# A change to a kernel

A Trainium2 kernel in raw Bass. Each change is traced through the code before it is run; then its result is given, and at the end why.

## The inputs

From the reference program:

~~~python
D_MODEL = 1024
BATCH = 1
SEQ = 512
DEPTH = 2
ATT_HEADS = 8
ATT_KV_GROUPS = 2
ATT_HPG = ATT_HEADS // ATT_KV_GROUPS
HEAD_DIM = 64
D_ATT = ATT_HEADS * HEAD_DIM
D_KV = ATT_KV_GROUPS * HEAD_DIM
N_BRANCH = 3
CMP_LEN = 32
CMP_STRIDE = 16
CMP_HIDDEN = 256
SLC_BLOCK = 64
SLC_TOPN = 16
WINDOW = 512
Q_BLOCK = 128
SEL_FORCE = 1.0e4
REL_BUCKETS = 32
REL_MAX_DIST = 128
GMLP_GROUPS = 4
GMLP_GROUP_DIM = 64
D_GMLP = GMLP_GROUPS * GMLP_GROUP_DIM
GMLP_CHUNK = 128
SSM_HEADS = 4
SSM_HEAD_DIM = 64
D_SSM = SSM_HEADS * SSM_HEAD_DIM
SSM_GROUPS = 2
SSM_STATE = 128
SSM_CONV = 4
SSM_CHUNK = 256
D_XBC = D_SSM + 2 * SSM_GROUPS * SSM_STATE
D_MIX = D_ATT + D_GMLP + D_SSM
D_ATT_IN = D_ATT + 6 * D_KV + ATT_HEADS * N_BRANCH
D_GMLP_IN = 2 * D_GMLP
D_SSM_IN = D_SSM + D_XBC + SSM_HEADS
D_IN = D_ATT_IN + D_GMLP_IN + D_SSM_IN
D_FF = 2816
N_SUB = 3
ALPHA = (2 * DEPTH) ** 0.25
BETA = (8 * DEPTH) ** -0.25
LN_EPS = 1e-5
_first_inputs = first_inputs
D_MIX_2 = D_MODEL
def setup_inputs(seed=0):
    out = dict(first_inputs(seed))
    for name, value in second_inputs(seed + 1).items():
        if name != "x":
            out[name + "_2"] = value
    return out
def setup_inputs(seed=0):
    import zlib
    import numpy as np
    out = dict(_drawn_inputs(seed))
    spreads = {}
    factors = {'dn_norm_g_2': 5.558, 'sc_norm_g_2': 3.063, 'norm2_g_2': 2.956, 'final_norm_g_2': 2.863}
    for name, (base, spread) in spreads.items():
        noise = np.random.default_rng([zlib.crc32(name.encode()), seed]).standard_normal(out[name].shape)
        drawn = base * np.exp(spread * noise) if base else spread * noise
        out[name] = __import__('jax').numpy.asarray(drawn.astype(out[name].dtype))
    for name, factor in factors.items():
        out[name] = (out[name] * factor).astype(out[name].dtype)
    return out
~~~

## The kernel

This version passes the check below. Parts that the changes do not touch are left out, as marked.

~~~python
import math
from collections import namedtuple
from contextlib import ExitStack, contextmanager
import numpy as np
import concourse.bass as bass
from concourse import mybir
F32 = mybir.dt.float32
F32R = mybir.dt.float32r
ALU = mybir.AluOpType
ACT = mybir.ActivationFunctionType
AX = mybir.AxisListType
P = 128
T = 512
TT = T // P
D = 1024
DT = D // P
# ... lines 17 to 22 left out
HEADS, GROUPS, HD = 8, 2, 64
HPG = HEADS // GROUPS
KV = GROUPS * HD
N_BRANCH = 3
CMP_LEN, CMP_STRIDE, CMP_HID = 32, 16, 256
N_CMP = (T - CMP_LEN) // CMP_STRIDE + 1
# ... lines 29 to 36 left out
D_SSM, SH, SG, NSTATE, SCONV = 256, 4, 2, 128, 4
# ... lines 38 to 46 left out
SCW, SCCONV = 512, 3
SCT = SCW // P
W2_COLS = 4 * DW + 2 * DH + 3 * SCW
LEVELS = 7
# ... lines 51 to 86 left out
    def half_pe(self, pe, M, half, S=None):
# ... lines 88 to 108 left out
    return nc.inline_tensor(np.ascontiguousarray(value, np.float32), name=name).ap()
# ... lines 110 to 114 left out
def product(pe, out, stationary, moving, first, last):
    (sh, sl), (mh, ml) = stationary, moving
    pe.matmul(out, sh, mh, start=first, stop=False, skip_group_check=True)
    pe.matmul(out, sh, ml, start=False, stop=False, skip_group_check=True)
    return pe.matmul(out, sl, mh, start=False, stop=last, skip_group_check=True)
# ... lines 120 to 132 left out
def setup(nc, M, I, ahead, hid):
# ... lines 134 to 137 left out
    with stage(nc, "setup", "consts tri_landed onehot x_landed rel_landed mask_row turned copied tape_ready tape_copied "
# ... lines 139 to 145 left out
        ada, part = sb("ada_chunks", 4, DT, T), sb("ada_part", 3, T)
# ... lines 147 to 278 left out
        def _(dve):
# ... lines 280 to 307 left out
            def low(d):
                dve.wait_ge(S.h_high, d + 1)
                low_part(dve, M.h_low[:, d, :], h[:, d % 4, :], M.h_high[:, d, :]).then_inc(S.h_ready, 1)
# ... lines 311 to 336 left out
ADA_K, ADA_PARTS = 2, 3
class Ada:
    def __init__(self, M, I, columns, finished):
        self.columns, self.finished = columns, finished
        self.M, self.I, self.pieces = M, I, len(columns) * (DT // ADA_K)
# ... lines 342 to 346 left out
    def sum(self, dve, S, n):
        chunk, k = n // (DT // ADA_K), ADA_K * (n % (DT // ADA_K))
        part = self.part[:, chunk % ADA_PARTS, :]
# ... lines 350 to 375 left out
        for part, l, s in self.finished:
# ... lines 377 to 380 left out
        M = self.M
        link = chain(dve, S.mod_chain)
        dve.wait_ge(S.ada_column, len(self.columns))
        for part, l, s, at in self.places()[0]:
# ... lines 385 to 411 left out
        for part, l, s, at in self.places()[0]:
# ... lines 413 to 428 left out
def carry_low(dve, S, M):
    i = TT - 2
    low_part(dve, half_tile(M, M.h_low, i, 1), half_bank(M, i, 1), half_tile(M, M.h_high, i, 1)).then_inc(S.carry_low, 1)
    dve.wait_ge(S.carry_high, 1)
    i = TT - 1
    low_part(dve, half_tile(M, M.h_low, i, 1), half_bank(M, i, 1), half_tile(M, M.h_high, i, 1)).then_inc(S.carry_low, 1)
class Down:
    SLOTS = 4
    def __init__(self, nc, memory, tag, M, I, boundary, w_down, raw, rows_high, rows_low, following, gate=None, gate_there=False, extra=0, vec=None):
        sb = tensors(nc, memory, tag + "_")
        self.following, self.gate_there, self.extra = following, gate_there, extra
        self.nc, self.M, self.I, self.boundary = nc, M, I, boundary
        self.rows = w_down.rearrange("(f p) n -> f p n", p=P)
        self.n = self.rows.shape[0]
        self.raw, self.high, self.low = raw, rows_high, rows_low
# ... lines 444 to 458 left out
        M, I, b = self.M, self.I, self.boundary
# ... lines 460 to 469 left out
    def load_rows(self, sp, S, f):
        if f >= self.raws:
            sp.wait_ge(S.rows_split, f - self.raws + 1)
        sp.dma_start(self.raw[f % self.raws], self.rows[f]).then_inc(self.landed(f)[0], 16)
# ... lines 474 to 480 left out
    def high_act(self, act, S, f):
# ... lines 482 to 485 left out
        if f >= self.SLOTS:
            act.wait_ge(S.down_done, f - self.SLOTS + 1)
# ... lines 488 to 490 left out
    def products(self, pe, i, f, act_parts, columns=range(2)):
        tokens = slice(i * P, (i + 1) * P)
        high, low = act_parts
# ... lines 494 to 518 left out
    def turn_pe(self, pe, S, i):
        if self.boundary.kind == "final":
            return
        if self.filled.get(i):
            pe.wait_ge(S.h_low, 1)
            keep_running(pe, self.M, 0, self.filled[i])
        if i == TT - 1:
            pe.wait_ge(S.next_low, 1)
            pe.wait_ge(S.h_low, 2)
# ... lines 528 to 536 left out
    def square_act(self, act, S, i, column, bias=None):
        M = self.M
# ... lines 539 to 544 left out
        M = self.M
# ... lines 546 to 552 left out
        M, kind = self.M, self.boundary.kind
# ... lines 554 to 574 left out
        M = self.M
# ... lines 576 to 587 left out
    def high_norm(self, act, S, i):
        M = self.M
        act.wait_ge(S.turned, i + 1)
        if i == TT - 1:
            act.copy(half_tile(M, M.h_high, i, 0), half_bank(M, i, 0)).then_inc(S.h_high, 1)
        else:
            act.copy(M.h_high[:, :, i * P:(i + 1) * P], M.ps[:, 2 * i:2 * i + 2, :].rearrange("p c (d n) -> p (c d) n", n=P)
                     ).then_inc(S.h_high, 1)
    def low_norm(self, dve, S, i):
        M = self.M
        tokens = slice(i * P, (i + 1) * P)
        dve.wait_ge(S.h_high, i + 1)
        if i >= TT - 2:
            return low_part(dve, half_tile(M, M.h_low, i, 0), half_bank(M, i, 0), half_tile(M, M.h_high, i, 0)).then_inc(S.h_low, 1)
        low_part(dve, M.h_low[:, :, tokens], M.ps[:, 2 * i:2 * i + 2, :].rearrange("p c (d n) -> p (c d) n", n=P),
                 M.h_high[:, :, tokens]).then_inc(S.h_low, 1)
# ... lines 604 to 619 left out
        M = self.M
# ... lines 621 to 636 left out
        M, kind = self.M, self.boundary.kind
# ... lines 638 to 680 left out
        M = self.M
# ... lines 682 to 719 left out
        self.M, self.I, self.layer, self.sub = M, I, layer, sub
# ... lines 721 to 725 left out
        x, M = self.M.xr[:, i, :], self.M
# ... lines 727 to 742 left out
def ffn(nc, M, I, tag, w_gate, w_up, w_down, boundary, mine, ahead=None, ada=None, residual=None, hid=None, carried=True):
# ... lines 744 to 746 left out
    with ExitStack() as memory, stage(nc, tag, signals, mine) as (block, S):
# ... lines 748 to 750 left out
        sil, rows = sb("sil", 2, T), sb("rows", 3, D)
        w_high, w_low = sr("w_high", 2, 2 * D), sr("w_low", 2, 2 * D)
# ... lines 753 to 801 left out
        def _(pe):
            for f in range(FT):
                s = f % 2
                high, low = view(w_high, s), view(w_low, s)
# ... lines 806 to 842 left out
        def _(act):
            def split(f):
# ... lines 845 to 847 left out
                act.copy(w_high[:, f % 2], M.raw[:, f % 2]).then_inc(S.wide_high, 1)
# ... lines 849 to 863 left out
            for ks in first_pieces:
                act.copy(view(w_high, 0)[:, 1, ks], view(M.raw, 0)[:, 1, ks]).then_inc(S.first_high, 1)
# ... lines 866 to 878 left out
        def _(dve):
            def split(f):
                dve.wait_ge(S.wide_high, f)
                low_part(dve, w_low[:, f % 2], M.raw[:, f % 2], w_high[:, f % 2]).then_inc(S.wide_split, 1)
# ... lines 883 to 899 left out
            for n, ks in enumerate(first_pieces):
                dve.wait_ge(S.first_high, n + 1)
                low_part(dve, view(w_low, 0)[:, 1, ks], view(M.raw, 0)[:, 1, ks], view(w_high, 0)[:, 1, ks]).then_inc(S.first_split, 1)
# ... lines 903 to 930 left out
def load_chunk(sp, M, landed, pieces, c):
    slot = M.raw[:, c % 2].rearrange("p (k n) -> p k n", k=DT)
    for cols, src in pieces[c]:
        sp.dma_start(slot[:, :, cols], src).then_inc(landed[c % 2], 16)
# ... lines 935 to 937 left out
class Chunks:
# ... lines 939 to 941 left out
        self.M, self.pieces, self.landed = M, pieces, landed
        self.raw = M.raw[:].rearrange("p s (k n) -> p s k n", k=DT)
        self.high, self.low = (rounded(nc, memory, tag + "_")(name, 2, DT, self.WIDTH) for name in ("w_high", "w_low"))
        self.width = [max(cols.stop for cols, _ in p) for p in pieces]
        self.landings = [16 * sum(len(pieces[j]) for j in range(c % 2, c + 1, 2)) for c in range(len(pieces))]
    def load_all(self, sp, S, first, ahead):
        for c in range(first, len(self.pieces)):
            if c == 2:
                sp.wait_ge(S.first_split, len(self.FIRST))
            else:
                sp.wait_ge(S.w_split, c - 2)
            load_chunk(sp, self.M, self.landed, self.pieces, c)
        if ahead is not None:
            sp.wait_ge(S.w_split, len(self.pieces) - 1)
# ... lines 956 to 961 left out
    def first_low(self, dve, S):
        carry_low(dve, S, self.M)
        for n, ks in enumerate(self.FIRST):
            dve.wait_ge(S.first_high, n + 1)
            low_part(dve, self.low[:, 0, ks, P:2 * P], self.raw[:, 0, ks, P:2 * P], self.high[:, 0, ks, P:2 * P]).then_inc(S.first_split, 1)
    def round_high(self, act, S, c):
        act.wait_ge(self.landed[c % 2], self.landings[c])
        cols = slice(0, self.width[c])
        act.copy(self.high[:, c % 2, :, cols], self.raw[:, c % 2, :, cols]).then_inc(S.w_high, 1)
    def round_low(self, dve, S, c):
        dve.wait_ge(S.w_high, c)
        cols = slice(0, self.width[c])
        low_part(dve, self.low[:, c % 2, :, cols], self.raw[:, c % 2, :, cols], self.high[:, c % 2, :, cols]).then_inc(S.w_split, 1)
    def parts(self, c, k, cols):
        return self.high[:, c % 2, k, cols], self.low[:, c % 2, k, cols]
def project(nc, M, I, tag, chunks, tiles, others=(), mine=None, ahead=None, dve_steps=None, act_steps=None, residual=None, pe_steps=None,
# ... lines 978 to 984 left out
    with ExitStack() as memory, stage(nc, tag, signals, mine) as (block, S):
# ... lines 986 to 1013 left out
        def _(pe):
            for n, (c, cols, i, _, _) in enumerate(tiles):
                if pe_steps and n in pe_steps:
                    pe_steps[n](pe, S)
                if c and tiles[n - 1][0] != c:
                    pe.wait_ge(S.w_split, c)
# ... lines 1020 to 1033 left out
                mm.then_inc(S.product, 1)
        @block.scalar
        def _(act):
            W.first_high(act, S)
            W.round_high(act, S, 1)
            for n, (c, _, i, engine, evacuate) in enumerate(tiles):
                if engine == "act":
                    act.wait_ge(S.product, n + 1)
                    evacuate(act, M.ps[:, n % banks, :], i).then_inc(S.act_evacuated, 1)
                if act_steps and n in act_steps:
                    act_steps[n](act, S)
                if n == last_tile[c] and c + 2 < len(chunks):
                    act.wait_ge(S.product, n + 1)
                    W.round_high(act, S, c + 2)
        @block.vector
        def _(dve):
# ... lines 1050 to 1052 left out
            for n, (c, _, i, engine, evacuate) in enumerate(tiles):
                if engine == "dve":
                    dve.wait_ge(S.product, n + 1)
                    evacuate(dve, M.ps[:, n % banks, :], i).then_inc(S.dve_evacuated, 1)
# ... lines 1057 to 1078 left out
def mixer1_tiles(A, order):
# ... lines 1080 to 1083 left out
    def blocks(j, g):
        def evacuate(dve, ps, i):
            for parity in range(2):
                half = ps[HD * parity:HD * (parity + 1)]
                ins = dve.tensor_copy(A.blk[HD * parity:HD * (parity + 1), j, :, g, 0:N_CMP], bass.AP(
                    tensor=half.tensor, offset=half.offset + parity,
                    ap=[list(half.ap[0]), [2, CMP_LEN // 2], [CMP_STRIDE, N_CMP]]))
            return ins
# ... lines 1092 to 1153 left out
PAIRS = CMP_LEN // 2
def compression_load(sp, M, landed, cmp_w1, n):
    slot = M.raw[:, n % 2].rearrange("p (m n) -> p m n", m=PAIRS // 2)
    src = cmp_w1[n % 2].rearrange("(m p) n -> p m n", p=P)[:, PAIRS // 2 * (n // 2):PAIRS // 2 * (n // 2 + 1), :]
    sp.dma_start(slot, src).then_inc(landed[n % 2], 16)
# ... lines 1159 to 1178 left out
def mixer1_attend(nc, M, A, I, l, mine, ahead):
# ... lines 1180 to 1185 left out
    ended = lambda half: [n for n, _, end in plan[half] if end == DT]
# ... lines 1187 to 1193 left out
    with ExitStack() as memory, stage(nc, f"attn_{l}", signals, mine) as (block, S):
# ... lines 1195 to 1211 left out
        def _(sp):
            for c in range(2, len(chunks)):
                if c == 2:
                    sp.wait_ge(S.first_split, DT)
                else:
                    sp.wait_ge(S.w_split, split_count(c - 2))
                load_chunk(sp, M, mine.landed, chunks, c)
            sp.wait_ge(S.w_split, split_count(len(chunks) - 1))
# ... lines 1220 to 1224 left out
        def _(pe):
            def scores(m):
# ... lines 1227 to 1230 left out
                for g in range(GROUPS):
                    rows = slice(HD * g, HD * (g + 1))
# ... lines 1233 to 1263 left out
            def dense(half):
                for n, begin, end in (plan[half] if half < 2 * N else []):
                    c, cols, i, _, _ = tiles[n]
                    if begin == 0 and n and tiles[n - 1][0] != c:
                        pe.wait_ge(S.w_split, split_count(c))
                    if begin == 0 and n >= 2:
                        pe.wait_ge(done[engine_of[n - 2]], evacuated(n - 2))
                    for k in range(begin, end):
                        if n == 0:
                            pe.wait_ge(S.first_split, k + 1)
                        w = W.parts(c, k, cols)
                        if i is None:
                            mm = product(pe, M.ps[:, 6 + n % 2, :], w, (M.h_high[:, k, :], M.h_low[:, k, :]), k == 0, k == DT - 1)
                        else:
                            tokens = slice(i * P, (i + 1) * P)
                            mm = product(pe, M.ps[:, 6 + n % 2, 0:cols.stop - cols.start],
                                         (M.h_high[:, k, tokens], M.h_low[:, k, tokens]), w, k == 0, k == DT - 1)
                    if end == DT:
                        mm.then_inc(S.product, 1)
# ... lines 1283 to 1329 left out
        def evacuate(engine, e, half):
            for n in (ended(half - 1) if 1 <= half <= 2 * N else []):
                if engine_of[n] == engine:
                    e.wait_ge(S.product, n + 1)
                    if n == first_silz:
                        e.wait_ge(S.convolved, XT)
                    tiles[n][4](e, M.ps[:, 6 + n % 2, :], tiles[n][2]).then_inc(done[engine], 1)
# ... lines 1337 to 1347 left out
        def _(act):
# ... lines 1349 to 1363 left out
            def dense(half):
                evacuate("act", act, half)
                for c, q in next_pieces(half):
                    high, _, raw = piece(c, q)
                    act.wait_ge(S.product, last_tile[c - 2] + 1)
                    act.wait_ge(W.landed[c % 2], W.landings[c])
                    act.copy(high, raw).then_inc(S.w_high, 1)
# ... lines 1371 to 1406 left out
        def _(dve):
# ... lines 1408 to 1448 left out
            def dense(half):
                evacuate("dve", dve, half)
                for c, q in next_pieces(half):
                    high, low, raw = piece(c, q)
                    dve.wait_ge(S.w_high, split_count(c) - PIECES + q + 1)
                    low_part(dve, low, raw, high).then_inc(S.w_split, 1)
# ... lines 1455 to 1496 left out
            def steps(half):
# ... lines 1498 to 1505 left out
            dve.memset(A.blk[:, :, :, :, N_CMP:], 0.0).then_inc(S.cleared, 1)
            for k in range(DT):
                dve.wait_ge(S.first_high, k + 1)
                low_part(dve, W.low[:, 0, k], W.raw[:, 0, k], W.high[:, 0, k]).then_inc(S.first_split, 1)
# ... lines 1510 to 1554 left out
def compression_products(pe, M, A, h, q):
    both, half = GROUPS * CMP_LEN, PAIRS // 2
    for j in range(2):
        slot = M.raw[:, j].rearrange("p (m n) -> p m n", m=half)
        mm = pe.matmul(M.ps[both * j:both * (j + 1), 6, 0:CMP_HID], A.blk[:, j, half * h + q].rearrange("p g n -> p (g n)"),
                       slot[:, q, :], start=(h == 0 and q == 0), stop=(h == 1 and q == half - 1), skip_group_check=True)
    return mm
def mixer1_rest(nc, M, A, I, l, mine, ahead):
# ... lines 1563 to 1565 left out
    both = GROUPS * pitch
    half = PAIRS // 2
    with ExitStack() as memory, stage(
# ... lines 1569 to 1573 left out
        square, xdt, decay = sb("square", SG, T), sb("xdt", TT, D_SSM), sb("decay", SH, starts[-1] + P)
        cs, ncs, root = A.cs, A.ncs, sb("root", SG * TT)
        unused = sb("unused", 1)
        cmp_x, cmp_h, kcT, vc = sb("cmp_x", CMP_HID), sb("cmp_h", 2, 2 * both), sb("kcT", N_CMP), sb("vc", GROUPS, HD)
# ... lines 1578 to 1584 left out
        tokens = lambda i: slice(i * P, (i + 1) * P)
        n_local, n_ssd = HEADS * HD // P, (HEADS * HD + D_GMLP) // P
# ... lines 1587 to 1596 left out
        def _(pe):
# ... lines 1598 to 1603 left out
            def rows(h):
# ... lines 1605 to 1608 left out
                mm.then_inc(S.rows, 1)
# ... lines 1610 to 1617 left out
            def outputs(g):
# ... lines 1619 to 1623 left out
                for k in range(TT):
                    for h in range(hpg * g, hpg * (g + 1)):
                        mm = pe.matmul(M.ps[HD * (h % hpg):HD * (h % hpg + 1), 2, k * P:T], xdt[:, k, h * HD:(h + 1) * HD],
# ... lines 1627 to 1629 left out
            def scores(i):
                if i:
                    pe.wait_ge(S.added, i)
# ... lines 1633 to 1642 stand in the diff
                if i:
                    pe.wait_ge(S.mix_low, i)
                else:
                    pe.wait_ge(S.keys_copied, 2)
                for h in range(HEADS):
                    mm = pe.transpose(M.ps[0:N_CMP, 6 + h // HPG, (h % HPG) * P:(h % HPG + 1) * P], score_c[:, i, h, :], M.ident[:])
                mm.then_inc(S.turned, 1)
            def values(i):
                pe.wait_ge(S.first_copied, i + 1)
                pe.wait_ge(S.second_copied, i + 1)
                for g in range(GROUPS):
                    pe.matmul(M.ps[HD * g:HD * (g + 1), 6, :], vc[0:N_CMP, g, :], turned_c[0:N_CMP, g * HPG * P:(g + 1) * HPG * P],
# ... lines 1655 to 1680 left out
            def keys_values():
# ... lines 1682 to 1687 left out
                for g in range(GROUPS):
                    for m in range(2):
                        mm = pe.matmul(M.ps[0:N_CMP, 7, HD * g:HD * (g + 1)], cmp_h[:, m, both + pitch * g:both + pitch * g + N_CMP],
                                       A.cmp_w2[:, 1, m, 0, :], start=(m == 0), stop=(m == 1))
                mm.then_inc(S.keys_ready, 1)
            def square_sums():
                pe.wait_ge(S.squared, SG)
# ... lines 1695 to 1745 left out
        def _(act):
            def decays(g, k):
                at, n = starts[k], T - k * P
                for h in range(hpg * g, hpg * (g + 1)):
                    col = SH * k + h
                    act.wait_ge(S.rows, h + 1)
# ... lines 1752 to 1761 left out
            def copy(i):
# ... lines 1763 to 1765 left out
                act.copy(turned_c[0:N_CMP, 0:HPG * P], M.ps[0:N_CMP, 6, :]).then_inc(S.first_copied, 1)
            def high_local(pair):
                act.wait_ge(S.local_turned, pair + 1)
                act.copy(M.h_high[:, n_local + pair, :], M.ps[:, 1, :]).then_inc(S.local_high, 1)
            def high_mix(i):
                act.wait_ge(S.values, i + 1)
                act.copy(M.h_high[:, 0:n_local, tokens(i)], mixed).then_inc(S.mix_high, 1)
            def squares(g):
                act.wait_ge(S.y_gated, g + 1)
                act.activation(square[:, g, :], xbc[:, g, :], ACT.Square).then_inc(S.squared, 1)
# ... lines 1776 to 1805 left out
            for g in range(SG):
                act.wait_ge(S.ssd_ready, g + 1)
                act.copy(M.h_high[:, n_ssd + g, :], xbc[:, g, :]).then_inc(S.ssd_high, 1)
            high_mix(3)
        @block.vector
        def _(dve):
# ... lines 1812 to 1841 left out
            def copy(i):
# ... lines 1843 to 1845 left out
                dve.tensor_copy(turned_c[0:N_CMP, HPG * P:], M.ps[0:N_CMP, 7, :]).then_inc(S.second_copied, 1)
            def low_mix(i):
                dve.wait_ge(S.mix_high, i + 1)
                low_part(dve, M.h_low[:, 0:n_local, tokens(i)], mixed, M.h_high[:, 0:n_local, tokens(i)]).then_inc(S.mix_low, 1)
# ... lines 1850 to 1862 left out
            def low_local(pair):
                dve.wait_ge(S.local_high, pair + 1)
                low_part(dve, M.h_low[:, n_local + pair, :], M.ps[:, 1, :], M.h_high[:, n_local + pair, :]).then_inc(S.local_low, 1)
# ... lines 1866 to 1882 left out
            def keys_values_copy():
# ... lines 1884 to 1888 left out
                dve.tensor_copy(vc[0:N_CMP].rearrange("p g d -> p (g d)"), M.ps[0:N_CMP, 7, 0:GROUPS * HD]).then_inc(S.keys_copied, 1)
# ... lines 1890 to 1935 left out
            dve.wait_ge(ahead.landed[0], 16 * GROUPS)
# ... lines 1937 to 1950 left out
def out_load(sp, M, landed, w_out, n, paired):
    if paired:
        for g in range(GROUPS):
            h = n + HPG * g
            sp.dma_start(out_slot(M, n)[HD * g:HD * (g + 1)], w_out[HD * h:HD * (h + 1), :]).then_inc(landed[n % 4], 16)
# ... lines 1956 to 1961 left out
def mix_out(nc, M, I, tag, w_out, boundary, mine, ahead, gate=None, first=False):
    with ExitStack() as memory, stage(nc, tag, "first_scaled first_high first_split" + DOWN_SIGNALS, mine) as (block, S):
        sb, sr = tensors(nc, memory, tag + "_"), rounded(nc, memory, tag + "_")
        w_high, w_low = sr("w_high", 4, D), sr("w_low", 4, D)
# ... lines 1966 to 2013 left out
        def _(dve):
            def rows(f):
# ... lines 2016 to 2022 left out
            for c in range(2):
                dve.wait_ge((S.first_high, S.rows_high)[c], 1)
                low_part(dve, half(down.low[0], c), half(down.raw[0], c), half(down.high[0], c)).then_inc((S.first_split, S.rows_split)[c], 1)
# ... lines 2026 to 2036 left out
        A = Memory()
        A.layer = l
        sb = tensors(nc, outer, f"a{l}_")
        A.mix, A.mix_local = sb("mix", TT, HEADS * HD), sb("mix_local", TT, D_GMLP + D_SSM)
        A.gate = A.mix_local[:].rearrange("p i n -> p (i n)")[:, 0:D]
# ... lines 2042 to 2046 left out
            A.qT = sb("qT", HPG, T)
# ... lines 2048 to 2081 left out
def mixer2_project(nc, M, A, I, l, mine, ahead):
# ... lines 2083 to 2122 left out
    def conv_silu(u):
        def step(act, S):
            act.wait_ge(S.conv_done, u + 1)
            act.activation(A.qkv[:, u, :], A.qkv[:, u, :], ACT.Silu).then_inc(S.silu_done, 1)
            if u < 2 * DH:
# ... lines 2128 to 2130 left out
                act.activation(A.sq[:, u % 4, :], A.qkv[:, u, :], ACT.Square).then_inc(S.square_ready, 1)
# ... lines 2132 to 2143 left out
    def sums(u):
        def step(pe, S):
# ... lines 2146 to 2148 left out
            pe.matmul(M.ps[:, 4 + u % 4, :], M.ones[:], A.sq[:, u % 4, :], start=True, stop=True).then_inc(S.summed, 1)
# ... lines 2150 to 2203 left out
    dve_steps.update({U + 1 + n: gain_and(n) for n in range(2 * TT)})
    dve_steps.update({U: last_norm})
    act_steps = {2 + u: conv_silu(u) for u in range(U)}
    act_steps.update({U + 4: steps_exp, U + 6: steps_log})
    pe_steps = {4 + u: sums(u) for u in range(2 * DH)}
    pe_steps.update({U + 2: turn_steps})
# ... lines 2210 to 2212 left out
GATED = 3 * SCT
def gated_load(sp, M, landed, w_in, e):
    c, kind = e // 3, e % 3
    a = 4 * DW + 2 * DH + SCW * kind + P * c
    slot = M.raw[:, (e % 4) // 2, (e % 2) * D:(e % 2 + 1) * D].rearrange("p (k n) -> p k n", k=DT)
    sp.dma_start(slot, w_in.rearrange("(k p) n -> p k n", p=P)[:, :, a:a + P]).then_inc(landed[e % 4], 16)
def gated_ahead(nc, M, tag, w_in):
    return Ahead(nc, tag, lambda sp, landed: [gated_load(sp, M, landed, w_in, e) for e in range(4)], 4)
def mixer2_delta(nc, M, A, I, l, mine, ahead):
    UNITS = TT * LEVELS
# ... lines 2223 to 2228 stand in the diff
               "w_high w_split product act_evacuated dve_evacuated gated squared sc_root sc_scaled pad gate_chain row_high", mine) as (block, S):
        sr = rounded(nc, memory, f"delta_{l}_")
        w_high, w_low = sr("w_high", 2, DT, P), sr("w_low", 2, DT, P)
# ... lines 2232 to 2245 left out
        HALVES = [slice(0, P // 2), slice(P // 2, P)]
        LAST = LEVELS - 1
        corner = lambda ap, h, half: head(ap[HALVES[half]], h)[:, HALVES[half]]
        crossed = lambda ap, rows, columns: heads(ap)[HALVES[rows], :, HALVES[columns]]
        raw = lambda e: M.raw[:, (e % 4) // 2, (e % 2) * D:(e % 2 + 1) * D].rearrange("p (k n) -> p k n", k=DT)
        tile_bank = lambda n: M.ps[:, 6 + n % 2, :]
        by_act = lambda e: e >= GATED or e % 2 == 0
        done = lambda e: S.act_evacuated if by_act(e) else S.dve_evacuated
        evacuated = lambda e: sum(by_act(f) == by_act(e) for f in sequence[:place[e] + 1])
        gated_dst = lambda e: (A.scT[:, e // 3, :], A.gate_c[:, (e // 3) % 2, :], A.prod[:, (e // 3) % 2, SCCONV - 1:])[e % 3]
        @block.sync
        def _(sp):
            for e in range(4, GATED):
                sp.wait_ge(S.w_split, e - 3)
                gated_load(sp, M, landed, I.w_in_2[l], e)
            sp.wait_ge(S.w_split, GATED)
# ... lines 2262 to 2283 stand in the diff
                if i >= 1:
                    pe.wait_ge(S.diff, i)
# ... lines 2286 to 2311 left out
                dense(i)
# ... lines 2313 to 2351 left out
                for h in range(DH):
                    mm = pe.transpose(head(M.ps[:, first_bank(u) + 1], h), head(Y[:, i], h), M.ident[:])
                mm.then_inc(S.y_turned, 1)
# ... lines 2355 to 2367 stand in the diff
                if i == 3:
                    pe.wait_ge(S.u_copied, 1)
                    pe.wait_ge(S.w_copied, 1)
                for h in range(DH):
                    mm = pe.matmul(head(M.ps[:, b], h), head(Y[:, i], h), head(A.vb[:, i], h), start=True, stop=True)
                mm.then_inc(S.u_ready, 1)
# ... lines 2374 to 2379 stand in the diff
                    pe.wait_ge(S.mix_ready, i - 1)
                for h in range(DH):
                    mm = pe.transpose(head(M.ps[:, 4 + i % 2], h), head(A.mix[:, i], h), M.ident[:])
# ... lines 2383 to 2416 left out
        def _(act):
            def high(e):
                act.wait_ge(landed[e % 4], 16 * (e // 4 + 1))
                if e >= 2:
                    act.wait_ge(S.product, place[e - 2] + 1)
                act.copy(w_high[:, e % 2], raw(e)).then_inc(S.w_high, 1)
            def evacuate(n):
                e = sequence[n]
                if by_act(e):
                    act.wait_ge(S.product, n + 1)
                    if e >= GATED:
                        if e > GATED:
                            act.wait_ge(S.sc_scaled, e - GATED)
                        act.activation(A.sc_root[:], tile_bank(n), ACT.Ln, scale=1.0 / P, bias=A.eps[:, 1:2]).then_inc(S.act_evacuated, 1)
                        act.wait_ge(S.act_evacuated, evacuated(e))
                        act.activation(A.sc_root[:], A.sc_root[:], ACT.Exp, scale=-0.5).then_inc(S.sc_root, 1)
                    else:
                        if e // 3 >= 2 and e % 3:
                            act.wait_ge(S.gated, e // 3 - 1)
                        act.copy(gated_dst(e), tile_bank(n)).then_inc(S.act_evacuated, 1)
                if e < GATED and e + 2 < GATED:
                    high(e + 2)
            def square(n):
                e = sequence[n]
                if e >= GATED or e % 3 < 2:
                    return
                c = e // 3
                act.wait_ge(S.gated, c + 1)
                if c:
                    act.wait_ge(S.product, place[GATED + c - 1] + 1)
                act.activation(A.sq[:], A.scT[:, c, :], ACT.Square).then_inc(S.squared, 1)
            def high_gated(c):
                act.wait_ge(S.sc_scaled, c + 1)
                if c == 0:
                    act.wait_ge(S.product, place[GATED - 1] + 1)
                act.copy(M.h_high[:, DH + c, :], A.scT[:, c, :]).then_inc(S.sc_high, 1)
# ... lines 2453 to 2468 left out
            for i in range(TT):
                act.wait_ge(S.g_rows, i + 1)
                act.activation(A.rows[:], M.ps[:, 0], ACT.Exp).then_inc(S.rows_exp, 1)
                act.wait_ge(S.diff, i + 1)
                act.activation(A.D[:, i], A.D[:, i], ACT.Exp).then_inc(S.decay, 1)
                evacuate(i)
                act.wait_ge(S.q_scaled, i + 1)
            for u in range(UNITS):
                if u >= TT:
# ... lines 2478 to 2492 stand in the diff
                act.wait_ge(S.mix_turned, i + 1)
                act.copy(M.h_high[:, 0:DH, i * P:(i + 1) * P], heads(M.ps[:, 4 + i % 2])).then_inc(S.mix_high, 1)
            for i in range(TT):
                act.wait_ge(S.o, i + 1)
                for h in range(DH):
                    ins = act.activation(head(A.rows, h), head(M.ps[:, 1 + i % 2], h), ACT.Square, accum_out=A.root[:, DH * i + h:DH * i + h + 1])
# ... lines 2499 to 2507 left out
        def _(dve):
            link, gate_link = chain(dve, S.chain), chain(dve, S.gate_chain)
            def low(e):
                dve.wait_ge(S.w_high, e + 1)
                low_part(dve, w_low[:, e % 2], raw(e), w_high[:, e % 2]).then_inc(S.w_split, 1)
            def gated_convolution(n, part):
                e = sequence[n]
                if e >= GATED or e % 3 < 2:
                    return
                c = e // 3
                x, y = A.prod[:, c % 2, :], A.gate_c[:, c % 2, :]
                if part == 0:
                    for tile in range(3 * c, 3 * c + 3):
                        dve.wait_ge(done(tile), evacuated(tile))
                    gate_link(dve.tensor_tensor(x[:, SCCONV - 1:], x[:, SCCONV - 1:], y, ALU.mult))
                    gate_link(dve.tensor_scalar(y, x[:, 0:T], A.sc_w[:, 0, c:c + 1], None, ALU.mult))
                    return
                j = part
                gate_link(dve.scalar_tensor_tensor(out=y, in0=x[:, j:j + T], scalar=A.sc_w[:, j, c:c + 1], in1=y,
                                                   op0=ALU.mult, op1=ALU.add))
                if part == SCCONV - 1:
                    dve.tensor_tensor(A.scT[:, c, :], y, A.scT[:, c, :], ALU.mult).then_inc(S.gated, 1)
            def evacuate(n):
                e = sequence[n]
                if e >= GATED:
                    c = e - GATED
                    dve.wait_ge(S.sc_root, c + 1)
                    dve.scalar_tensor_tensor(out=A.scT[:, c, :], in0=A.scT[:, c, :], scalar=A.sc_g[:, c:c + 1], in1=A.sc_root[:],
                                             op0=ALU.mult, op1=ALU.mult).then_inc(S.sc_scaled, 1)
                    return
                if not by_act(e):
                    dve.wait_ge(S.product, n + 1)
# ... lines 2540 to 2547 stand in the diff
                if n:
                    dve.wait_ge(S.t1, u - TT + 1)
# ... lines 2550 to 2557 left out
            low(0)
            gate_link(dve.memset(A.prod[:, :, 0:SCCONV - 1], 0.0))
            low(1)
# ... lines 2561 to 2567 left out
            for i in range(TT):
                D, LT = A.D[:, i], A.LT[:, i]
                dve.wait_ge(S.rows_exp, i + 1)
                link(dve.tensor_tensor(heads(D), heads(M.ps[:, 0]), cols(A.G, i), ALU.subtract))
                dve.scalar_tensor_tensor(out=heads(D), in0=heads(D), scalar=0.0, in1=M.mask_neg[:].unsqueeze(1).to_broadcast(
# ... lines 2573 to 2578 stand in the diff
                dve.tensor_tensor(LT, LT, M.ps[:, 1], ALU.mult).then_inc(S.lt_ready, 1)
                dve.wait_ge(S.qk, i + 1)
                dve.tensor_tensor(A.qk[:, i], M.ps[:, 3], D, ALU.mult).then_inc(S.qk_ready, 1)
# ... lines 2582 to 2585 left out
                dve.tensor_tensor(q[:, :, i * P:(i + 1) * P], q[:, :, i * P:(i + 1) * P], heads(A.rows[:]), ALU.mult
# ... lines 2587 to 2593 left out
            def update(u):
                n, i = u // TT, u % TT
                b = first_bank(u)
                if n == 0:
                    dve.wait_ge(S.t1, u + 1)
                    dve.tensor_tensor(heads(X[:, i]), eye, heads(M.ps[:, b]), ALU.subtract).then_inc(S.xy_ready, 1)
                else:
                    dve.wait_ge(S.xy_ready, u - TT + 1)
                    dve.wait_ge(S.x_up, u - TT + 1)
                    if n < LAST:
                        dve.tensor_tensor(Y[:, i], Y[:, i], M.ps[:, b], ALU.subtract).then_inc(S.xy_ready, 1)
                    else:
# ... lines 2606 to 2625 stand in the diff
            for i in range(TT):
                dve.wait_ge(S.u_ready, i + 1)
                dve.tensor_copy(A.u[:, i], M.ps[:, first_bank(UNITS + i)]).then_inc(S.u_copied, 1)
                if i:
                    low_gated(i - 1)
# ... lines 2631 to 2637 left out
            def low_output(i):
                dve.wait_ge(S.mix_high, i + 1)
                tokens = slice(i * P, (i + 1) * P)
                low_part(dve, M.h_low[:, 0:DH, tokens], heads(M.ps[:, 4 + i % 2]), M.h_high[:, 0:DH, tokens]).then_inc(S.mix_ready, 1)
            state, vn = heads(A.state[:]), A.v_new[:]
            for i in range(TT):
# ... lines 2644 to 2646 left out
                if i < TT - 1:
# ... lines 2648 to 2650 left out
                        link(dve.tensor_tensor(state, state, cols(A.gain[:, 32:48], i), ALU.mult))
                        dve.wait_ge(S.s_add, i + 1)
                        dve.tensor_tensor(A.state[:], A.state[:], M.ps[:, 3], ALU.add).then_inc(S.s_ready, 1)
# ... lines 2654 to 2663 stand in the diff
                    low_output(0)
            gate_output(TT - 1)
            for i in range(1, TT):
                low_output(i)
def mixer2(nc, M, I, l, mine, ahead):
    with ExitStack() as outer:
        A = Memory()
        A.layer = l
        sb = tensors(nc, outer, f"b{l}_")
        A.mix, A.scT = sb("mix", TT, DW), sb("scT", SCT, T)
        rows_ahead = out_ahead(nc, M, f"out2_{l}", I.w_out_2[l], False)
        with ExitStack() as memory:
# ... lines 2676 to 2678 left out
            A.sc_w, A.sc_g, A.eps = sb("sc_w", SCCONV, SCT), sb("sc_g", SCT), sb("eps", 2)
            delta_ahead = gated_ahead(nc, M, f"delta_{l}", I.w_in_2[l])
            with ExitStack() as inner:
# ... lines 2682 to 2685 left out
                A.sq, A.inverse = sb("sq", 4, T), sb("inverse", 4, T)
                mixer2_project(nc, M, A, I, l, mine, delta_ahead)
            M.early_scope.close()
            with ExitStack() as inner:
# ... lines 2690 to 2692 left out
                A.rows, A.state, A.v_new = sb("rows", DW), sb("state", DW), sb("v_new", DW)
                A.G, A.gain, A.bg, A.root = sb("G", 16), sb("gain", 48), sb("bg", 16), sb("root", 16)
                A.prod, A.gate_c, A.sq, A.sc_root = sb("prod", 2, T + SCCONV - 1), sb("gate_c", 2, T), sb("sc_sq", T), sb("sc_root", T)
# ... lines 2696 to 2699 left out
def program(nc, I, out):
    HELD.clear()
    with ExitStack() as memory:
        sb, sr = tensors(nc, memory, "m_"), rounded(nc, memory, "m_")
        M = Memory()
        M.xr = sb("xr", TT, D)
        M.h_high, M.h_low = sr("h_high", DT, T), sr("h_low", DT, T)
        M.ident, M.tri, M.ones = sb("ident", P), sb("tri", T + 3 * P), sb("ones", P)
        M.raw = sb("raw", 2, 2 * D)
        M.first_high, M.first_low = sr("first_high", 2 * P), sr("first_low", 2 * P)
        M.stat, M.nmean, M.rstd = sb("stat", 16), sb("nmean", TT), sb("rstd", 2 * TT)
        M.ps = memory.enter_context(nc.psum_tensor("m_ps", [P, 8, T], F32))
# ... lines 2712 to 2750 left out
        M.levels, M.mask_neg = sb("levels", LEVELS, P), sb("mask_neg", P)
# ... lines 2752 to 2779 left out
~~~

## The check

Each version is built for the chip and then run in the instruction-level simulator with its race detector on. The run must end, and the outputs must be finite and agree with the reference within bounds. A version can fail by a data race, a semaphore race, a deadlock, NaN or inf, wrong values, a read of memory that it has not written, or a refusal by the build. The simulator fills memory that was never written with NaN and refuses most reads of bytes that still belong to an earlier tile. The race detector takes semaphore waits and drains, with what follows from them, as order. Queue order serves between TensorE's matmuls and transposes, except in the row-tile case below; on another engine it does not order a compute instruction's write after an earlier compute instruction's read, whatever the distance. It also counts as data races, when nothing orders them, two engines on one PSUM bank and 32-partition quadrant, reads included; two matmuls from different row tiles of one tiling mode into one bank and quadrant; and two Pool instructions in which different Q7 cores both read or both write the same 16 partitions, the cores being counted from each operand's start partition. A wait on an engine's compute instruction covers its earlier compute instructions. Most reads of SBUF or PSUM bytes last written under another tensor's name are refused, padding included.

## Change 1, to the kernel above

~~~diff
--- before.py
+++ after.py
@@ -1633,10 +1633,11 @@
                 else:
                     pe.wait_ge(S.keys_copied, 1)
                     pe.wait_ge(S.local_low, 2)
-                for h in range(HEADS):
-                    rows = slice(HD * (h // HPG), HD * (h // HPG + 1))
-                    mm = pe.matmul(M.ps[:, (3, 1)[h // HPG], N_CMP * (h % HPG):N_CMP * (h % HPG + 1)],
-                                   A.qT[rows, h % HPG, i * P:(i + 1) * P], kcT[rows, :], start=True, stop=True)
+                for a in range(HPG):
+                    for g in range(GROUPS):
+                        rows = slice(HD * g, HD * (g + 1))
+                        mm = pe.matmul(M.ps[:, (3, 1)[g], N_CMP * a:N_CMP * (a + 1)],
+                                       A.qT[rows, a, i * P:(i + 1) * P], kcT[rows, :], start=True, stop=True)
                 mm.then_inc(S.scores, 1)
             def turn(i):
                 pe.wait_ge(S.normed, i + 1)
@@ -2223,6 +2224,13 @@
     sequence = [e for c in range(SCT) for e in [3 * c] + ([GATED + c - 2] if c >= 2 else []) + [3 * c + 1, 3 * c + 2]]
     sequence += [GATED + SCT - 2, GATED + SCT - 1]
     place = {e: n for n, e in enumerate(sequence)}
+    final = len(sequence) - 1
+    steps = [(n, k) for n in range(TT, final) for k in range(DT if sequence[n] < GATED else 3)]
+    SLOTS = 3 * (UNITS - TT)
+    slot_of = lambda s: s * SLOTS // len(steps)
+    last_unit = {n: 1 + slot_of(s) // 3 for s, (n, k) in enumerate(steps) if sequence[n] < GATED or k == 0}
+    last_unit.update({n: -1 for n in range(TT - 1)})
+    ended = lambda u: [n for n in range(final) if last_unit.get(n) == u]
     with ExitStack() as memory, stage(nc, f"delta_{l}", "sums chain gains gain_exp g_rows diff decay rows_exp q_scaled kk qk "
                "lt_ready qk_ready k_turned v_turned nat_ready masked t1 t1_copied x_up xy_ready y_turned x_copied u_ready w_ready u_copied w_copied "
                "ws state_read v_new o o_squared o_copied o_normed s_add s_ready root_ready prep_free mix_turned mix_high mix_ready sc_high "
@@ -2262,22 +2270,30 @@
             ahead.load(sp)
         @block.tensor
         def _(pe):
-            def dense(*numbers):
-                for n in numbers:
-                    e = sequence[n]
+            def dense_step(n, k):
+                e = sequence[n]
+                if k == 0:
                     if n >= 2:
                         pe.wait_ge(done(sequence[n - 2]), evacuated(sequence[n - 2]))
                     if n == 1:
                         pe.wait_ge(S.gains, 1)
-                    if e >= GATED:
-                        pe.wait_ge(S.squared, e - GATED + 1)
-                        mm = pe.matmul(tile_bank(n), M.ones[:], A.sq[:], start=True, stop=True)
-                    else:
-                        pe.wait_ge(S.w_split, e + 1)
-                        for k in range(DT):
-                            mm = product(pe, tile_bank(n), (w_high[:, e % 2, k, :], w_low[:, e % 2, k, :]),
-                                         (M.h_high[:, k, :], M.h_low[:, k, :]), k == 0, k == DT - 1)
+                if e >= GATED:
+                    pe.wait_ge(S.squared, e - GATED + 1)
+                    pe.matmul(tile_bank(n), M.ones[:], A.sq[:], start=True, stop=True).then_inc(S.product, 1)
+                    return
+                if k == 0:
+                    pe.wait_ge(S.w_split, e + 1)
+                mm = product(pe, tile_bank(n), (w_high[:, e % 2, k, :], w_low[:, e % 2, k, :]),
+                             (M.h_high[:, k, :], M.h_low[:, k, :]), k == 0, k == DT - 1)
+                if k == DT - 1:
                     mm.then_inc(S.product, 1)
+            def dense(n):
+                for k in range(DT if sequence[n] < GATED else 1):
+                    dense_step(n, k)
+            def dense_slot(slot):
+                for s, (n, k) in enumerate(steps):
+                    if slot_of(s) == slot and (sequence[n] < GATED or k == 0):
+                        dense_step(n, k)
             pe.matmul(M.ps[:, 7, 0:16], tri, g_all, start=True, stop=True)
             pe.matmul(M.ps[:, 7, 16:32], M.ones[:], g_all, start=True, stop=True).then_inc(S.sums, 1)
             for i in range(TT):
@@ -2355,13 +2371,13 @@
             for u in range(UNITS + 1):
                 if u < UNITS:
                     first_product(u)
-                if u % 2 and 4 + u // 2 < len(sequence) - 1:
-                    dense(4 + u // 2)
+                dense_slot(3 * (u - 1))
                 if u:
                     updates(u - 1)
+                dense_slot(3 * (u - 1) + 1)
                 if TT <= u - 2 < UNITS - TT:
                     turn_inverse(u - 2)
-            dense(len(sequence) - 1)
+                dense_slot(3 * (u - 1) + 2)
             for i in range(TT):
                 b = first_bank(UNITS + i)
                 pe.wait_ge(S.xy_ready, min(UNITS, UNITS - 2 + i))
@@ -2374,6 +2390,7 @@
                 for h in range(DH):
                     mm = pe.matmul(head(M.ps[:, b + 1], h), head(A.kbg[:, i], h), head(Y[:, i], h), start=True, stop=True)
                 mm.then_inc(S.w_ready, 1)
+            dense(final)
             def turn_output(i):
                 pe.wait_ge(S.o_normed, i + 1)
                 if i >= 2:
@@ -2478,15 +2495,21 @@
                     copy(u)
                 if TT <= u - 2 < UNITS - TT:
                     copy_inverse(u - 2)
-                if u >= 3 and u % 2 and 4 + (u - 3) // 2 < len(sequence) - 1:
-                    evacuate(4 + (u - 3) // 2)
-                if u >= 5 and u % 2 and 2 + (u - 5) // 2 < len(sequence) - 1:
-                    square(2 + (u - 5) // 2)
-            evacuate(len(sequence) - 1)
+                for n in ended(u):
+                    evacuate(n)
+                for n in ended(u - 6):
+                    square(n)
             for i in range(TT):
                 act.wait_ge(S.w_ready, i + 1)
                 act.copy(A.wT[:, i], M.ps[:, first_bank(UNITS + i) + 1]).then_inc(S.w_copied, 1)
-                high_gated(i)
+                if i == 0:
+                    for u in range(UNITS - 6, UNITS):
+                        for n in ended(u):
+                            square(n)
+                if i < TT - 1:
+                    high_gated(i)
+            evacuate(final)
+            high_gated(TT - 1)
             act.wait_ge(ahead.landed[0], 16)
             act.copy(M.first_high[:], row).then_inc(S.row_high, 1)
             def high_output(i):
@@ -2540,8 +2563,9 @@
                     if e // 3 >= 2 and e % 3:
                         dve.wait_ge(S.gated, e // 3 - 1)
                     dve.tensor_copy(gated_dst(e), tile_bank(n)).then_inc(S.dve_evacuated, 1)
-                if e + 2 < GATED:
-                    low(e + 2)
+            def split_ahead(n):
+                if sequence[n] + 2 < GATED:
+                    low(sequence[n] + 2)
             eye = M.ident[:].unsqueeze(1).to_broadcast([P, DH, P])
             def mask(u):
                 n, i = u // TT, u % TT
@@ -2573,6 +2597,7 @@
                     [P, DH, P]), op0=ALU.min, op1=ALU.add).then_inc(S.diff, 1)
                 if i:
                     evacuate(i - 1)
+                    split_ahead(i - 1)
                 dve.wait_ge(S.decay, i + 1)
                 dve.wait_ge(S.kk, i + 1)
                 link(dve.tensor_tensor(LT, M.ps[:, 2], D, ALU.mult))
@@ -2606,20 +2631,18 @@
                         y = crossed(Y[:, i], 0, 1)
                         dve.tensor_tensor(y, y, crossed(M.ps[:, b], 0, 1), ALU.subtract).then_inc(S.xy_ready, 1)
             evacuate(TT - 1)
+            split_ahead(TT - 1)
             for u in range(UNITS):
                 if u + 2 < UNITS:
                     mask(u + 2)
+                for n in ended(u):
+                    evacuate(n)
                 update(u)
-                n = 4 + (u - 3) // 2
-                if u >= 3 and u % 2 and n < len(sequence) - 1:
-                    evacuate(n)
-                if u >= 1 and u % 2 and 2 <= n - 1 < len(sequence) - 1:
-                    gated_convolution(n - 1, 0)
-                if u >= 2 and u % 2 == 0 and 2 <= n - 1 < len(sequence) - 1:
-                    gated_convolution(n - 1, 1)
-                if u >= 3 and u % 2 and 2 <= n - 2 < len(sequence) - 1:
-                    gated_convolution(n - 2, 2)
-            evacuate(len(sequence) - 1)
+                for n in ended(u):
+                    split_ahead(n)
+                for part in range(SCCONV):
+                    for n in ended(u - 2 - part):
+                        gated_convolution(n, part)
             def low_gated(c):
                 dve.wait_ge(S.sc_high, c + 1)
                 low_part(dve, M.h_low[:, DH + c, :], A.scT[:, c, :], M.h_high[:, DH + c, :])
@@ -2654,10 +2677,12 @@
                     else:
                         dve.wait_ge(S.s_add, i + 1)
                         dve.tensor_copy(A.state[:], M.ps[:, 4]).then_inc(S.s_ready, 1)
+                if i == 1:
+                    low_gated(TT - 1)
                 if i:
                     gate_output(i - 1)
                 else:
-                    low_gated(TT - 1)
+                    evacuate(final)
                     dve.wait_ge(S.row_high, 1)
                     low_part(dve, M.first_low[:], row, M.first_high[:])
                 if i == TT - 1:
~~~

### Trace

**Step 1. The hunks.**
- `mixer1_rest.scores`: the loop over `h` becomes `a` outer, `g` inner. It touches banks 3 and 1.
- `mixer2_delta` tables: `final`, `steps`, `SLOTS`, `slot_of`, `last_unit`, `ended` are new.
- PE: `dense` is cut into `dense_step`, spread by `dense_slot`. It touches banks 6 and 7 and `S.product`; `dense(final)` moves after the u/w loop.
- ACT: `evacuate` and `square` follow `ended`. The final evacuation and `high_gated(3)` come after the `w_copied` loop.
- DVE: `low(e + 2)` leaves `evacuate` for `split_ahead`, convolution parts follow `ended`, `evacuate(final)` moves to i = 0 of the state loop, and `low_gated(3)` to i = 1.

**Step 2. Scores.** Old h = 4g + a gave bank (3,1)[g], column 31a, rows 64g. The new lines give the same operands. Adjacent matmuls now lie in different row tiles. Could they share a bank? g = 0 writes only bank 3 and g = 1 only bank 1, so no. `start=True` clears bits over the bank, but no column accumulates across instructions. The last `mm` is still g = 1, a = 3, and a wait on it covers the earlier ones.

**Step 3. Tables.** GATED = 12, SCT = 4, so `sequence` = 0,1,2,3,4,5,6,12,7,8,9,13,10,11,14,15 and final = 15. Steps over n = 4..14: eight dense tiles × 8 plus three × 3 = 73. UNITS = 28, SLOTS = 72. `slot_of(0)` = 0, and `slot_of(s)` = s − 1 for s = 1..72, so every step has a slot in 0..71. PE trip u runs slots 3(u−1)..3(u−1)+2, so u = 1..24 covers them all; u = 0 has negative slots and matches none.

`last_unit`: 4→3, 5→5, 6→8, 7→8, 8→12, 9→14, 10→17, 11→17, 12→21, 13→23, 14→24, and 0,1,2→−1. n = 3 is absent. Is it lost? Its evacuation and split are called before the loops, and e = 3 has neither convolution nor square, so nothing is missing.

**Step 4. PE k = 0 waits against their producers.**
- n=4, trip 1: needs n=2 evacuated (before the loop) and `low(4)`, from `split_ahead(2)`.
- n=5, trip 3: n=3 evacuated, `low(5)` from `split_ahead(3)`, both before the loop.
- n=6, trip 6: n=4 at ACT trip 3; `low(6)` at DVE trip 3.
- n=7 (e=12), trip 8: n=5 at DVE trip 5; `squared` 1 from `square(2)` at ACT trip 5, which needs `gated` 1 from part 2 at DVE trip 3.
- n=8, trip 9: n=6 at trip 8; `low(7)` at DVE trip 5.
- n=9, trip 12: n=7 at trip 8; `low(8)` at trip 8.
- n=10, trip 15: n=8 at 12; `low(9)` at 12.
- n=11 (e=13), trip 17: n=9 at 14; `squared` 2 at ACT 11, `gated` 2 at DVE 9.
- n=12, trip 18: n=10 at 17; `low(10)` at 14.
- n=13, trip 21: n=11 at 17; `low(11)` at 17.
- n=14 (e=14), trip 24: n=12 at 21; `squared` 3 at ACT 20, `gated` 3 at DVE 18.
Every producer stands in an earlier trip, so no cycle starts here.

**Step 5. Can DVE block itself?** `evacuate(n)` now stands before `update(u)`. For u ≥ 4, `update(u)` waits on `x_up` number u − 3, that of `updates(u)`, issued in PE trip u + 1. The evacuation needs only PE trip u, whose last pieces besides the dense slots are `updates(u-1)` and `turn_inverse(u-2)`. The ready `mask(u+2)` also precedes it. At u = 8, n=7's matmul sits in slot 23, after `turn_inverse(6)`; DVE then waits `sc_root` 1 from ACT trip 8. None of the printed lines there needs `update(8)`. Some internals of `first_product` and `copy` are left out, so their waits cannot be read. u = 17 has the same shape with n=10, 11.

**Step 6. Weight slots.** `high(e)` waits `S.product` for e − 2 before overwriting `w_high[e%2]`. `low(e)` waits `w_high` e + 1, so `w_low` inherits that order. Taking n in order keeps e, and thus the counts, rising. At e = 12, 13, 14 `split_ahead` does nothing, as ACT's guard does for `high`.

**Step 7. Partial sums.** A tile's group now stays open while other matmuls run. Among 4-byte matmuls and transposes, which are all that this kernel has, only a `first_mm` in the same bank and quadrant clears its bits, as the Trainium skill's PSUM page says. Tiles alternate banks 6 and 7 and are consecutive, not interleaved. Printed loop writers use `first_bank` banks; its definition is left out, but the i = 3 waits on copies 1 fit three pairs, 0 to 5.

**Step 8. Convolution.** SCCONV = 3, so parts 0, 1, 2 run at `last_unit` + 2, 3, 4: n=2 at trips 1,2,3; n=5 at 7,8,9; n=9 at 16,17,18; n=13 at 25,26,27. The last fits in `range(28)`. Two convolutions never overlap. Reuse of `prod` and `gate_c` for c = 2, 3 is held by `wait_ge(S.gated, e // 3 - 1)`, with `gated` on the last reader.

**Step 9. Squares left over.** ACT's loop reaches `ended(21)`. `range(UNITS - 6, UNITS)` covers 22..27, which yields n=13 (a real square) and n=14 (returns). `square(13)` waits `gated` 4 (DVE trip 27) and `product` 15 (PE trip 24), which also frees `A.sq`.

**Step 10. The tail.** PE runs the u/w products, needing `w_copied` 1 and `u_copied` 1, then `dense(final)`: it needs n=13 evacuated (DVE 23) and `squared` 4 (ACT, i = 0). ACT i = 0 copies before squaring, so `w_copied` 1 is not held up. `high_gated(0)` waits `product` 14, the last dense reader of `h_high`. DVE's `low_gated(0..2)` pair with ACT's 0..2.

Then ACT runs `evacuate(final)`: `product` 16, `sc_scaled` 3 (DVE evacuated n=14 at trip 24), Ln, wait, Exp, `sc_root` 4. ACT next waits `sc_scaled` 4 in `high_gated(3)`. DVE at i = 0 does `evacuate(final)` first, giving 4, and only then waits `row_high` 1, which ACT issues after `high_gated(3)`. Swapped, those two would hang; as printed they meet. `low_gated(3)` at i = 1 waits `sc_high` 4, already on its way.

**Step 11. Late use of bank 7.** `dense(final)` writes bank 7 and ACT reads it while the state loop begins. The printed state lines use banks 1 to 5. Some PE lines there are left out; no printed line touches bank 7.

**Step 12. Late buffers.** `A.sc_root` and `A.scT[:, 3]` are ordered by the `sc_scaled`, `sc_root` and `sc_high` chain. The late `h_low` write touches chunk DH + 3, disjoint from `low_output`'s 0:DH, and `dense` readers ended at `product` 14.

**Step 13. Weighing.** No fault is found. The riskiest access is the late Ln over `A.sc_root` from bank 7, closed by `act.wait_ge(S.sc_scaled, e - GATED)` and `S.product`. The riskiest meeting is DVE against ACT at the tail, closed by `evacuate(final)` preceding `wait_ge(S.row_high, 1)`. The forecast is a pass, with doubt left for the omitted lines.

Verdict before the run: it passes the check (chance of passing: 87 in 100).

### Result

The version passed the check.

## Why change 1 passed

A near version failed with a data race:

~~~text
PsumBankConflict: PSUM bank conflict (core 0): Activation READ(m_ps) and the earlier PE WRITE(m_ps) both use PSUM bank 6, partitions 0-31, and nothing orders them: the earlier instruction is PE instruction #10718 and engine Activation is only synchronized with PE instructions through #10701.
Prior Instruction I-19934 :  PE Matmult out=[dt.float32@m_ps_set+3072:[[4096, 128], [1, 512]]] in=[dt.float32r@m_h_high_set+1024:[[4096, 128], [1, 512]], dt.float32r@delta_0_w_low_set+256:[[2048, 128], [1, 128]]] start_tensor_calc=False stop_tensor_calc=False tile_size=(128, 128) tile_position=(0, 0) 
[cut]
~~~

From that version to this one (the hunks that bear on the fault; 4 others are left out):

~~~diff
--- before.py
+++ after.py
@@ -2496,5 +2496,5 @@
                 if TT <= u - 2 < UNITS - TT:
                     copy_inverse(u - 2)
-                for n in ended(u - 1):
+                for n in ended(u):
                     evacuate(n)
                 for n in ended(u - 6):
@@ -2630,10 +2632,13 @@
                         dve.tensor_tensor(y, y, crossed(M.ps[:, b], 0, 1), ALU.subtract).then_inc(S.xy_ready, 1)
             evacuate(TT - 1)
+            split_ahead(TT - 1)
             for u in range(UNITS):
                 if u + 2 < UNITS:
                     mask(u + 2)
+                for n in ended(u):
+                    evacuate(n)
                 update(u)
-                for n in ended(u - 1):
-                    evacuate(n)
+                for n in ended(u):
+                    split_ahead(n)
                 for part in range(SCCONV):
                     for n in ended(u - 2 - part):
~~~

The easiest break was `last_unit.update({n: -1 for n in range(TT - 1)})`. Tiles 0 to 2 are evacuated before the unit loop. Their −1 exists so that `ended(u - 6)` meets tile 2's square at trip 5 and `ended(u - 2 - part)` its convolution at trips 1 to 3. The evacuation must never see −1. `for n in ended(u): evacuate(n)` with u from 0 cannot.

The near version called `ended(u - 1)`, which at u = 0 is `ended(-1)` = [0, 1, 2], so ACT evacuated tiles 0 and 2 a second time. Their waits, `product` 1 and 3, were long met, so nothing orders the repeated bank 6 read after PE's newer writes. The PE write named is bank 6 (3072 = 6 × 512), k = 2, `w_low` slot 0, which fits tile 4 (e = 4), written in PE trip 1. The reading instruction is cut, so this pairing is likely. The DVE loop had the same `ended(u - 1)`.

The rule that two engines on one bank and quadrant need an order comes from the message, and the Trainium skill's PSUM page agrees. Here each tile is evacuated once, after its own `product`, and `dense_step` waits for tile n − 2's evacuation before rewriting the bank.

The trace in hindsight. The forecast was right. Steps 3 and 4 decided it: the recounted slots, `last_unit` trips and wait producers agree with the code. One gap: step 3 records "0,1,2→−1" but never asks whether the evacuating loops can meet −1; they cannot, since u starts at 0. Step 5 rests on left-out lines for which `updates` call raises `x_up`, and step 7 guesses that `first_bank` stays in banks 0 to 5; step 11 also has unseen PE lines. The pass settles these doubts for the simulator only; a chip run is not run.

To carry over. When a schedule table uses a sentinel such as −1 for work already done, evaluate every offset lookup at the first trip, because a shift of one can replay that work with waits already met.
